# A change to a kernel

A Trainium2 kernel in raw Bass. Each change is traced through the code before it is run; then its result is given, and at the end why.

## The inputs

From the reference program:

~~~python
D_MODEL = 1024
BATCH = 1
SEQ = 512
DEPTH = 1
CHUNK = 64
EPS = 1e-6
NEG = -1e30
SWA_HEADS = 8
SWA_KV_HEADS = 2
SWA_HEAD_DIM = 64
SWA_WINDOW = 128
SWA_WINDOW_CHUNKS = SWA_WINDOW // CHUNK
MLA_HEADS = 8
MLA_Q_RANK = 256
MLA_KV_RANK = 128
MLA_NOPE_DIM = 64
MLA_ROPE_DIM = 32
MLA_V_DIM = 64
MLA_Q_BLOCK = 128
ROPE_THETA = 10000.0
SWA_Q_COLS = SWA_HEADS * SWA_HEAD_DIM
SWA_KV_COLS = SWA_KV_HEADS * SWA_HEAD_DIM
IN_COLS = SWA_Q_COLS + 2 * SWA_KV_COLS + MLA_Q_RANK + MLA_KV_RANK + MLA_ROPE_DIM
D_MIX = SWA_HEADS * SWA_HEAD_DIM + MLA_HEADS * MLA_V_DIM
PEER_HEADS = 8
PEER_N_KEYS = 128
PEER_N_EXPERTS = PEER_N_KEYS * PEER_N_KEYS
PEER_KEY_DIM = 128
PEER_TOPK = 16
PEER_TOKEN_BLOCK = 128
kernel_name = "hybrid_swa_mla_peer_adaln_block"
_drawn_inputs = setup_inputs
def setup_inputs(seed: int = 0) -> dict:
    key = jax.random.key(seed)
    ks = jax.random.split(key, 24)
    f32 = jnp.float32
    L = DEPTH
    def nrm(k, shape, scale):
        return jax.random.normal(k, shape, f32) * scale
    def gain(k, shape):
        return 1.0 + 0.05 * jax.random.normal(k, shape, f32)
    x = jax.random.normal(ks[0], (BATCH, SEQ, D_MODEL), f32)
    c = jax.random.normal(ks[1], (BATCH, D_MODEL), f32)
    positions = (jnp.arange(SEQ, dtype=jnp.int32)[None, :]
                 + jax.random.randint(ks[2], (BATCH, 1), 0, 1024, dtype=jnp.int32))
    return {
        'x': x,
        'c': c,
        'positions': positions,
        'w_ada': nrm(ks[3], (L, D_MODEL, 6 * D_MODEL), 0.5 * D_MODEL ** -0.5),
        'b_ada': nrm(ks[4], (L, 6 * D_MODEL), 0.02),
        'norm1_g': gain(ks[5], (L, D_MODEL)),
        'norm2_g': gain(ks[6], (L, D_MODEL)),
        'w_in': nrm(ks[7], (L, D_MODEL, IN_COLS), D_MODEL ** -0.5),
        'swa_q_norm': gain(ks[8], (L, SWA_HEAD_DIM)),
        'swa_k_norm': gain(ks[9], (L, SWA_HEAD_DIM)),
        'swa_sinks': nrm(ks[10], (L, SWA_HEADS), 1.0),
        'mla_q_a_norm': gain(ks[11], (L, MLA_Q_RANK)),
        'mla_kv_a_norm': gain(ks[12], (L, MLA_KV_RANK)),
        'mla_w_uq': nrm(ks[13], (L, MLA_Q_RANK, MLA_HEADS * (MLA_NOPE_DIM + MLA_ROPE_DIM)), MLA_Q_RANK ** -0.5),
        'mla_w_ukv': nrm(ks[14], (L, MLA_KV_RANK, MLA_HEADS * (MLA_NOPE_DIM + MLA_V_DIM)), MLA_KV_RANK ** -0.5),
        'mla_q_norm': gain(ks[15], (L, MLA_NOPE_DIM + MLA_ROPE_DIM)),
        'mla_k_norm': gain(ks[16], (L, MLA_NOPE_DIM + MLA_ROPE_DIM)),
        'w_out': nrm(ks[17], (L, D_MIX, D_MODEL), D_MIX ** -0.5),
        'peer_w_query': nrm(ks[18], (L, D_MODEL, PEER_HEADS * PEER_KEY_DIM), D_MODEL ** -0.5),
        'peer_sub_keys': nrm(ks[19], (L, PEER_HEADS, 2, PEER_N_KEYS, PEER_KEY_DIM // 2), (PEER_KEY_DIM // 2) ** -0.5),
        'peer_u': nrm(ks[20], (L, PEER_N_EXPERTS, D_MODEL), D_MODEL ** -0.5),
        'peer_v': nrm(ks[21], (L, PEER_N_EXPERTS, D_MODEL), PEER_HEADS ** -0.5),
    }
def setup_inputs(seed=0):
    import zlib
    import numpy as np
    out = dict(_drawn_inputs(seed))
    spreads = {}
    factors = {'norm1_g': 4.591,
     'swa_q_norm': 6.842,
     'swa_k_norm': 7.026,
     'mla_q_a_norm': 8.0,
     'mla_kv_a_norm': 4.289,
     'mla_q_norm': 8.0,
     'mla_k_norm': 8.0,
     'norm2_g': 5.47}
    for name, (base, spread) in spreads.items():
        noise = np.random.default_rng([zlib.crc32(name.encode()), seed]).standard_normal(out[name].shape)
        drawn = base * np.exp(spread * noise) if base else spread * noise
        out[name] = __import__('jax').numpy.asarray(drawn.astype(out[name].dtype))
    for name, factor in factors.items():
        out[name] = (out[name] * factor).astype(out[name].dtype)
    return out
~~~

## The kernel

This version passes the check below. Parts that the changes do not touch are left out, as marked.

~~~python
import concourse.bass as bass
from concourse import mybir
from concourse.alu_op_type import AluOpType as ALU
from contextlib import ExitStack
F32 = mybir.dt.float32
F32R = mybir.dt.float32r
I32 = mybir.dt.int32
U32 = mybir.dt.uint32
ACT = mybir.ActivationFunctionType
X = mybir.AxisListType.X
P = 128
D = 1024
T = 512
KD = D // P
# ... lines 15 to 19 left out
MH, NOPE, ROPE, VD = 8, 64, 32, 64
QK = NOPE + ROPE
# ... lines 22 to 29 left out
PH, NK, KTOP, PD = 8, 128, 16, 64
NT = NK
HB = 4
CH = 512
# ... lines 34 to 37 left out
XR = P // XT
TD = ND * P - XT
SLOTS = PH * KTOP
SU = SLOTS + SLOTS // XR
S0, SEARCH, BUILD, GP, GB = 11, 17, P // (2 * HB), 16, 4
NROWS = 7
# ... lines 44 to 50 left out
def build(nc, xT, c, positions, position_cols, w_ada, b_ada, norm1_g, norm2_g, w_in, swa_q_norm, swa_k_norm,
# ... lines 52 to 54 left out
    with ctx:
        def sem(name):
            return ctx.enter_context(nc.semaphore(name))
        BASE = 16512
        END = 229344
        def region(start, entries):
            out, at = [], start
# ... lines 62 to 69 left out
        (res, ident, ones, iota, cT, b_cols, ada, g1, g2, gs, eps, spent), at0 = region(BASE, [
            ("res", [P, KD, T], F32),
            ("ident", [P, P], F32), ("ones", [P, P], F32), ("iota", [P, P], F32),
            ("cT", [P, KD], F32), ("b_cols", [P, 6 * KD], F32), ("ada", [P, 6 * KD], F32),
            ("g1", [P, KD], F32), ("g2", [P, KD], F32), ("gs", [P, KD], F32), ("eps", [P, 1], F32), ("spent", [P, 3], F32)])
        ring, at1 = region(at0, [(f"ring{i}", [P, KD, CH], F32) for i in range(3)])
        (hT,), at2 = region(at1, [("hT", [P, KD, T], F32)])
        (oT,), _ = region(at1, [("oT", [P, KD, T], F32)])
        (m_late,), _ = region(at0, [("m_late", [P, 2, 2 * MH, QK], F32)])
        (wlo0, whi0, wlo2), _ = region(at0, [("wlo0", [P, KD, CH], F32R), ("whi0", [P, KD, CH], F32R), ("wlo2", [P, KD, CH], F32R)])
        (oTlo,), _ = region(at1, [("oTlo", [P, KD, T], F32R)])
# ... lines 81 to 96 left out
        accs = m2[:].rearrange("p a h d -> p (a h d)")[:, 1024:2048].rearrange("p (a c) -> p a c", a=2)
# ... lines 98 to 111 left out
        (qpT,), _ = region(at1, [("qpT", [P, PH, T], F32)])
        (h2hi, h2lo), at3 = region(at2, [("h2hi", [P, KD, T], F32R), ("h2lo", [P, KD, T], F32R)])
        (y_more,), _ = region(at2, [("y_more", [P, D], F32)])
        (h2T,), at_h = region(at3, [("h2T", [P, KD, T], F32)])
        (skT, rstd2), at_h = region(at_h, [("skT", [P, PH, NK], F32), ("rstd2", [P, T], F32)])
        (whi1,), _ = region(at_h, [("whi1", [P, KD, CH], F32R)])
        (oThi,), _ = region(at2, [("oThi", [P, KD, T], F32R)])
        (sout0, sout1), at_h = region(at_h, [("sout0", [P, 2 * PH, NK], F32), ("sout1", [P, 2 * PH, NK], F32)])
        (sout2,), _ = region(at0, [("sout2", [P, 2 * PH, NK], F32)])
# ... lines 121 to 132 left out
        (wS, E, Ef, E2, wg, aa, cc, spread), at_t = region(at_t, [
            ("wS", [P, P], F32), ("E", [P, SLOTS], U32), ("Ef", [P, SLOTS], F32), ("E2", [P, SU - SLOTS], U32),
            ("wg", [P, SU], F32), ("aa", [P, SU], F32), ("cc", [P, SU], F32), ("spread", [P, XT], F32)])
        at_c = max(at_t, at_a)
        at4 = at_c
        raw, at4 = region(at4, [(f"raw{b}", [P, D], F32) for b in range(3)])
        hi, at4 = region(at4, [(f"hi{b}", [P, D], F32R) for b in range(3)])
        lo, at4 = region(at4, [(f"lo{b}", [P, D], F32R) for b in range(3)])
        act_out, at4 = region(at4, [(f"act_out{b}", [P, TD], F32) for b in range(2)])
        rows, at4 = region(at4, [(f"rows{b}", [P, D], F32) for b in range(3)])
        row_res, _ = region(BASE, [(f"row_res{b}", [P, D], F32) for b in range(4)])
# ... lines 144 to 154 left out
        ps = ctx.enter_context(nc.psum_tensor("ps", [P, 8, 512], F32))
# ... lines 156 to 159 left out
        x1 = nc.dram_tensor("x1", (P, KD, T), F32).ap()
        more = nc.dram_tensor("more", (2, XT, SLOTS), F32).ap()
# ... lines 162 to 166 left out
        chunk_in = [sem(f"chunk_in{i}") for i in range(6)]
# ... lines 168 to 173 left out
        eps_ready = sem("eps_ready")
        sd1 = sem("sd1")
        ada_done = sem("ada_done")
        ada_read = sem("ada_read")
# ... lines 178 to 183 stand in the diff
        z_sb = sem("z_sb")
        z_stat = sem("z_stat")
        z_var = sem("z_var")
        z_sd = sem("z_sd")
# ... lines 188 to 244 left out
        s_in = sem("s_in")
        s_free = sem("s_free")
        eq_ready = sem("eq_ready")
        x_cols = sem("x_cols")
        x_tok_ready = sem("x_tok_ready")
        e_ready = sem("e_ready")
        x1_out = sem("x1_out")
        x1_in = sem("x1_in")
        more_ready = sem("more_ready")
        more_out = sem("more_out")
        more_in = sem("more_in")
        spread_ready = sem("spread_ready")
        row_in = [sem(f"row_in{b}") for b in range(NROWS)]
        row_used = sem("row_used")
        aa_gelu = sem("aa_gelu")
        cc_ready = sem("cc_ready")
# ... lines 261 to 266 stand in the diff
        a_out = [sem(f"a_out{b}") for b in range(2)]
        gate_in = [sem(f"gate_in{b}") for b in range(2)]
        act_back = [sem(f"act_back{b}") for b in range(4)]
        c_mul = sem("c_mul")
        c_hi = sem("c_hi")
        c_lo = sem("c_lo")
        y_ps = sem("y_ps")
        y_sb = sem("y_sb")
# ... lines 275 to 278 left out
        weights_of = {"ada": w_ada, "in": w_in, "out": w_out, "query": peer_w_query}
        chunks, slot, place, uses = [], [], {}, [0] * 6
        for kind, j, at in (("ada", 2, 0), ("ada", 3, 1), ("ada", 0, 3), ("ada", 1, 4), ("in", 1, 2), ("in", 2, 0), ("in", 0, 1),
                            ("ada", 4, 3), ("ada", 5, 4), ("ada", 8, 3), ("ada", 9, 4), ("out", 0, 2), ("out", 1, 0),
                            ("ada", 6, 5), ("ada", 7, 5), ("query", 0, 2), ("query", 1, 0), ("ada", 10, 5), ("ada", 11, 5)):
            place[kind, j] = len(chunks)
            chunks.append((kind, weights_of[kind], j, min(CH, weights_of[kind].shape[1] - j * CH)))
            slot.append((at, uses[at]))
            uses[at] += 1
        ada_order = [j for kind, _, j, _ in chunks if kind == "ada"]
        direct = [ada_order[1], ada_order[3]]
        prepared = [j for j in ada_order if j not in direct]
        def acc(j):
            return (accs_late if j in (6, 7, 10, 11) else accs)[:, prepared.index(j) % 2, :]
        def ada_at(col):
# ... lines 294 to 299 stand in the diff
        def chunk(n):
            at = slot[n][0]
            return ring[at][:] if at < 3 else spare[at - 3]
        NSMALL = 11
# ... lines 304 to 326 left out
            return q % 6 if q < 2 * TT else 6
        build_at = {p: S0 + (p - 1) * (SEARCH + BUILD) + SEARCH for p in range(1, TT)}
        search_at = {p: build_at[p] - SEARCH for p in range(1, TT)}
        search_at[0] = 0
# ... lines 331 to 337 stand in the diff
        for p in range(1, TT):
# ... lines 339 to 348 stand in the diff
            return (p - 1) * 2 * BUILD + 2 * i + half
        NGROUPS = 2 * sum(steps_of.values())
        def dense(of, k):
            return of[:, k, 0:TD]
# ... lines 353 to 358 left out
        def _(sp):
            def load_chunk(n):
                at, before = slot[n]
                if before:
                    sp.wait_ge(chunk_used[at], before)
                _, w, j, cols = chunks[n]
                sp.dma_start(chunk(n)[:, :, 0:cols],
                             w[:, j * CH:j * CH + cols].rearrange("(k p) n -> p k n", p=P)).then_inc(chunk_in[at], 16)
            sp.dma_start(cT[:], c).then_inc(c_in, 16)
            sp.dma_start(res[:], xT).then_inc(x_in, 16)
            load_chunk(0)
            load_chunk(1)
            for n in range(2, place["out", 1]):
                load_chunk(n)
            sp.wait_ge(mt_ps, 4 * TT)
            load_chunk(place["out", 1])
            sp.wait_ge(o_sb, NU)
            for n in range(place["ada", 6], place["ada", 10]):
                load_chunk(n)
            sp.wait_ge(mix_ps, KD)
# ... lines 379 to 385 stand in the diff
                sp.dma_start(raw[m % 3][:], src).then_inc(t_in[m % 3], 16)
            load_chunk(place["ada", 10])
            for m in range(2):
                load_tile(m)
            load_chunk(place["ada", 11])
            load_tile(2)
            sp.wait_ge(x1_ready, KD)
            sp.dma_start(x1, res[:]).then_inc(x1_out, 16)
            for p in range(1, TT):
                sp.wait_ge(s_copied, p + 1)
                sp.dma_start(keys[p], sout[p][:].rearrange("p a n -> p (a n)")).then_inc(s_out[p % 2], 16)
            def send_gates(p, part):
                sp.wait_ge(g_sb, p * 2 * BUILD + 2)
                part_ = slice(part * (NT // GP), (part + 1) * (NT // GP))
                sp.dma_start(gates[p - 1, :, part_, :], stage[:, part_, :]).then_inc(g_out, 16)
            def load_weights(n):
                if n >= 4:
                    sp.wait_ge(c_mul, n - 3)
                if n % GB == 0:
                    b = n // GB
                    sp.dma_start(gate[b % 2][:], gates[:, :, n:n + GB, :].rearrange("a p i t -> p a i t")).then_inc(gate_in[b % 2], 16)
                sp.wait_ge(a_out[n % 2], 16 * (n // 2 + 2))
                sp.dma_start(act_in[n % 4][:], gelus[n]).then_inc(act_back[n % 4], 16)
            for m in range(3, NT + 2):
                load_tile(m)
                for p in range(1, TT):
                    if m == (6 if p == 1 else build_at[p - 1] + 3):
                        sp.wait_ge(s_free, p)
                        sp.wait_ge(s_out[p % 2], 16 * ((p + 1) // 2))
                        sp.dma_start(s[:].rearrange("p a n -> p (a n)"), keys[p]).then_inc(s_in, 16)
# ... lines 416 to 418 left out
                if m == build_at[TT - 1] + 6:
                    sp.wait_ge(more_ready, 1)
                    sp.dma_start(more[0], Ef[P - XT:P, :]).then_inc(more_out, 16)
                    sp.dma_start(more[1], IJW[P - XT:P, 2, :, :].rearrange("p h k -> p (h k)")).then_inc(more_out, 16)
                if m == build_at[TT - 1] + 8:
                    sp.wait_ge(more_out, 32)
                    sp.dma_start(E2[:].bitcast(F32), more[0].rearrange("t (r k) -> (t r) k", r=XR)).then_inc(more_in, 16)
                    sp.dma_start(wg[:, SLOTS:SU], more[1].rearrange("t (r k) -> (t r) k", r=XR)).then_inc(more_in, 16)
                if m == tail_at + 4:
                    sp.wait_ge(oh_used, NGROUPS + 2)
                    sp.wait_ge(g_out, 16 * GP * (ND - 1))
                    for n in range(4):
                        load_weights(n)
            for n in range(NT):
                if n + 2 < NT:
# ... lines 434 to 443 stand in the diff
        def _(pool):
            nc.gpsimd.memset(eps[:], EPS).then_inc(eps_ready, 1)
            nc.gpsimd.memset(ones[:], 1.0).then_inc(const, 1)
            nc.gpsimd.iota(iota[:], pattern=[[1, P]], base=0, channel_multiplier=0,
# ... lines 448 to 452 left out
            def sum_squares(out, squares, ready, done, count):
                for k in range(1, count):
# ... lines 455 to 457 left out
                    nc.gpsimd.tensor_tensor(out, squares[:, 0, :] if k == 1 else out, squares[:, k, :], ALU.add).then_inc(done, 1)
# ... lines 459 to 467 left out
            def low_u(m):
                pool.wait_ge(t_hi, m + 1)
                nc.gpsimd.tensor_tensor(lo[m % 3][:], raw[m % 3][:], hi[m % 3][:].bitcast(F32), ALU.subtract).then_inc(u_lo, 1)
            def gather(g):
                if g == 0:
                    pool.wait_ge(e_ready, 1)
                    pool.wait_ge(x_tok_ready, 1)
                    pool.wait_ge(x1_out, 16)
                if g >= NROWS:
                    pool.wait_ge(row_used, g - NROWS + 1)
                if g == SLOTS:
                    pool.wait_ge(more_in, 32)
                table, slot_ = (u_rows, g) if g < SU else (v_rows, g - SU)
                at = E[:, slot_:slot_ + 1] if slot_ < SLOTS else E2[:, slot_ - SLOTS:slot_ - SLOTS + 1]
                nc.gpsimd.indirect_dma_start(rows[g % NROWS], None, table,
# ... lines 483 to 489 stand in the diff
                    g += 1
            while g < 2 * SU:
                gather(g)
                g += 1
        @block.scalar
        def _(act):
            steps = [0]
            def settled(ins):
                steps[0] += 1
                ins.then_inc(act_step, 1)
                act.wait_ge(act_step, steps[0])
            act.sem_inc(gelu_done, 1)
            act.sem_inc(g_sb, 2)
            for b in range(2):
                act.sem_inc(a_out[b], 16)
# ... lines 505 to 518 left out
            for k in range(KD):
                nc.scalar.activation(hT[:, k, :], res[:, k, :], ACT.Square).then_inc(sq1, 1)
            act.wait_ge(const, 1)
            act.wait_ge(ms1, 1)
# ... lines 523 to 529 stand in the diff
                nc.scalar.activation(hT[:, k, :], hT[:, k, :], ACT.Identity, bias=ada[:, k:k + 1]).then_inc(h_ready, 1)
            act.dma_start(wuq[:], mla_w_uq.rearrange("(k p) n -> p k n", p=P)).then_inc(up_in, 16)
            act.dma_start(wukv[:], mla_w_ukv).then_inc(up_in, 16)
            def copy_z(n, tt):
                q = z_order.index(n) * TT + tt
                cols = chunks[place["in", n]][3]
                act.wait_ge(z_ps, q + 1)
                dst, src = z[:, tt, n * CH:n * CH + cols], ps[:, z_bank(q), 0:cols]
# ... lines 538 to 540 left out
                nc.scalar.activation(dst, src, ACT.Copy).then_inc(z_sb, 1)
# ... lines 542 to 562 left out
            for tt in range(TT):
                act.wait_ge(zt_ps, tt + 1)
                nc.scalar.activation(kcT[:, :, tt * P:(tt + 1) * P], ps[:, tt, :].rearrange("p (g t) -> p g t", g=4),
                                     ACT.Copy).then_inc(zt_sb, 1)
            def copy_projections(tt):
# ... lines 568 to 570 left out
                nc.scalar.activation(mq[:, 512:768], ps[:, 1, 0:256], ACT.Copy).then_inc(up_sb, 1)
                act.wait_ge(up_ps, 2 * tt + 2)
                nc.scalar.activation(kvm[:, tt, :], ps[:, 2:4, :].rearrange("p a b -> p (a b)"), ACT.Copy).then_inc(up_sb, 1)
# ... lines 574 to 585 left out
            def copy_queries(tt):
                act.wait_ge(zq_ps, tt + 1)
                nc.scalar.activation(qTs[:, :, tt * P:(tt + 1) * P], ps[:, tt, :].rearrange("p (g t) -> p g t", g=SG),
                                     ACT.Copy).then_inc(zq_sb, 1)
# ... lines 590 to 623 left out
            def exponentials(u):
                kind, b, _, _ = units[u]
# ... lines 626 to 637 left out
            def copy_pt(u):
                kind, b, _, _ = units[u]
# ... lines 640 to 643 left out
                nc.scalar.activation(pt[:, u % 2, slots_, :], ps[:, 4 + u % 2, :].rearrange("p (s q) -> p s q", q=P)[:, slots_, :],
                                     ACT.Copy).then_inc(pt_sb, 1)
            exponentials(0)
            whi, n = parts["out", 0][0], place["out", 0]
            for u in range(NU):
# ... lines 649 to 651 left out
                if u == 16:
                    act.wait_ge(chunk_in[slot[n][0]], 16 * (slot[n][1] + 1))
# ... lines 654 to 660 left out
                if 24 <= u < 24 + KD // 2:
                    nc.scalar.activation(oThi[:, u - 24, :], oT[:, u - 24, :], ACT.Copy).then_inc(o_hi, 1)
            def high_w(key):
                n = place[key]
                act.wait_ge(chunk_in[slot[n][0]], 16 * (slot[n][1] + 1))
                nc.scalar.activation(parts[key][0][:], chunk(n), ACT.Copy).then_inc(w_hi, 1)
            act.wait_ge(o_sb, NU)
            for k in range(KD // 2, KD):
                nc.scalar.activation(oThi[:, k, :], oT[:, k, :], ACT.Copy).then_inc(o_hi, 1)
            high_w(("out", 1))
            nc.scalar.activation(spent[:, 1:2], eps[:], ACT.Sqrt)
            for k in range(KD):
                act.wait_ge(x1_ready, k + 1)
                nc.scalar.activation(h2T[:, k, :], res[:, k, :], ACT.Square).then_inc(sq2, 1)
# ... lines 675 to 685 left out
            for h in range(PH):
                act.wait_ge(qp_ps, h + 1)
                nc.scalar.activation(qpT[:, h, :], ps[:, h % 4, :], ACT.Copy).then_inc(qp_sb, 1)
            def high(m):
# ... lines 690 to 692 left out
                elif m >= NT + 3:
                    act.wait_ge(y_ps, m - NT - 2)
                nc.scalar.activation(hi[m % 3][:], raw[m % 3][:], ACT.Copy).then_inc(t_hi, 1)
# ... lines 696 to 709 left out
            act.sem_inc(gelu_done, 1)
            def gelu(n):
                act.wait_ge(a_ps, n + 1)
                act.wait_ge(a_out[n % 2], 16 * (n // 2 + 1))
                nc.scalar.activation(act_out[n % 2][:], ps[:, DOT_BANKS[n % 2], 0:TD], ACT.Gelu).then_inc(gelu_done, 1)
                act.wait_ge(gelu_done, n + 3)
                act.dma_start(gelus[n], act_out[n % 2][:]).then_inc(a_out[n % 2], 16)
            def weigh_one_hot(p, i, half):
# ... lines 718 to 721 left out
                for t in range(HB):
                    col = (2 * i + half) * HB + t
                    last = nc.scalar.activation(ohW[half][:, t, :], eqI[:, half, t, :], ACT.Copy, scale=wS[:, col:col + 1])
                last.then_inc(ohw_ready, 1)
            def copy_gates(p, i, half):
                q, col = group(p, i, half), (2 * i + half) * HB
                act.wait_ge(oh_used, q + 3)
                nc.scalar.activation(stage[:, :, col:col + HB],
                                     ps[:, 2 + half, :].rearrange("p (t i) -> p i t", t=HB), ACT.Copy).then_inc(g_sb, 1)
# ... lines 731 to 733 left out
            def high_c(n):
                act.wait_ge(c_mul, n + 1)
                if n >= 4:
                    act.wait_ge(y_ps, n - 3)
                nc.scalar.activation(chi[n % 4][:], cf[n % 2][:], ACT.Copy).then_inc(c_hi, 1)
            high(2)
            for n in range(NT):
                if n >= 1:
                    high(n + 2)
                if n in building:
# ... lines 744 to 749 left out
                    if i == 0 and p >= 2:
                        act.wait_ge(g_out, 16 * GP * (p - 1))
                    for half in range(2):
                        copy_gates(p, i, half)
# ... lines 754 to 760 stand in the diff
                for p in range(TT):
                    if n == search_at[p] + (9 if p == 0 else 14):
                        weights(p)
            for n in range(NT):
# ... lines 765 to 769 left out
        def _(pe):
            def arrived(n):
                at, before = slot[n]
                pe.wait_ge(chunk_in[at], 16 * (before + 1))
            def modulation(j):
                order = prepared.index(j)
                pe.wait_ge(acc_done, order + 1)
                for q in range(CH // P):
                    col = j * (CH // P) + q
                    last = nc.tensor.matmul(ada_at(col), acc(j)[:, q * P:(q + 1) * P],
                                            ones[:, 0:1], start=True, stop=True)
                last.then_inc(ada_done, 1)
            def modulation_row(j):
# ... lines 783 to 795 stand in the diff
            pe.sem_inc(oh_used, 2)
            pe.wait_ge(const, 3)
            pe.wait_ge(c_in, 16)
            pe.wait_ge(sq1_sum, KD - 1)
            nc.tensor.matmul(ps[:, 6, :], ones[:], rstd1, start=True, stop=True).then_inc(ms1, 1)
# ... lines 801 to 806 left out
            def z_tile(n, tt):
                at = place["in", n]
                q = z_order.index(n) * TT + tt
                if tt == 0:
                    arrived(at)
# ... lines 812 to 815 left out
                cols = chunks[at][3]
# ... lines 817 to 824 left out
                if tt == TT - 1:
                    pe.wait_ge(z_ps, q + 1)
                    pe.sem_inc(chunk_used[slot[at][0]], 1)
# ... lines 828 to 846 left out
            def project(tt):
                cols = slice(tt * P, (tt + 1) * P)
# ... lines 849 to 898 left out
            def transposes(u):
                kind, b, _, _ = units[u]
# ... lines 901 to 964 left out
            pe.sem_inc(chunk_used[slot[place["out", 0]][0]], 1)
# ... lines 966 to 973 left out
            pe.sem_inc(chunk_used[slot[place["out", 1]][0]], 1)
# ... lines 975 to 977 left out
            nc.tensor.matmul(ps[:, 5, :], ones[:], h2T[:, KD - 1, :], start=False, stop=True).then_inc(ms2, 1)
# ... lines 979 to 982 left out
            pe.sem_inc(chunk_used[slot[place["query", 0]][0]], 1)
# ... lines 984 to 991 left out
            pe.sem_inc(chunk_used[slot[place["query", 1]][0]], 1)
# ... lines 993 to 1009 left out
            def turn_tokens(part, done):
# ... lines 1011 to 1013 left out
                else:
                    pe.wait_ge(row_used, SLOTS)
                for k in range(KD):
                    cols = slice(k * P, (k + 1) * P)
# ... lines 1018 to 1024 stand in the diff
                    cols = slice(k * P, (k + 1) * P)
                    nc.tensor.matmul(out, hi[n % 3][:, cols], dense(h2hi, k), start=(k == 0), stop=False)
                    nc.tensor.matmul(out, hi[n % 3][:, cols], dense(h2lo, k), start=False, stop=False)
                    last = nc.tensor.matmul(out, lo[n % 3][:, cols], dense(h2hi, k), start=False, stop=(k == KD - 1))
# ... lines 1029 to 1057 left out
            def mix(n):
# ... lines 1059 to 1063 left out
                for d in (1, 2, 3, 6, 7, 4, 5, 0) if n == 0 else range(KD):
                    if n == 0 and d == 7:
                        pe.wait_ge(gelu_done, NT + 1)
                    if n == 0 and d == 4:
                        pe.wait_ge(row_used, SU)
                    if n == 0 and d == 0:
                        pe.wait_ge(gelu_done, NT + 2)
                    cols = slice(d * P, (d + 1) * P)
                    out = ps[:, d, 0:TD]
                    nc.tensor.matmul(out, hi[m % 3][:, cols], chi[n % 4][:], start=(n == 0), stop=False)
                    nc.tensor.matmul(out, hi[m % 3][:, cols], clo[n % 4][:], start=False, stop=False)
                    last = nc.tensor.matmul(out, lo[m % 3][:, cols], chi[n % 4][:], start=False, stop=False)
                last.then_inc(y_ps, 1)
            for n in range(NT - 2):
# ... lines 1078 to 1084 stand in the diff
                    m = NT + n
# ... lines 1086 to 1092 stand in the diff
                nc.tensor.matmul(ps[:, d, TD:ND * P], y_more[:, cols], spread[:], start=True, stop=True).then_inc(y_ps, 1)
        @block.vector
        def _(dve):
            steps = [0]
            def settled(ins):
                steps[0] += 1
                ins.then_inc(dve_step, 1)
                dve.wait_ge(dve_step, steps[0])
            tt_ = nc.vector.tensor_tensor
# ... lines 1102 to 1104 left out
            def modulate(j):
                n = place["ada", j]
                order = prepared.index(j)
                at, before = slot[n]
                dve.wait_ge(chunk_in[at], 16 * (before + 1))
                if order >= 2:
                    dve.wait_ge(ada_done, ada_order.index(prepared[order - 2]) + 1)
                sums = acc(j)
                settled(nc.vector.tensor_scalar(sums, chunk(n)[:, 0, :], cT[:, 0:1], None, ALU.mult))
                for k in range(1, KD):
                    settled(nc.vector.scalar_tensor_tensor(out=sums, in0=chunk(n)[:, k, :], scalar=cT[:, k:k + 1],
                                                           in1=sums, op0=ALU.mult, op1=ALU.add))
                dve.sem_inc(chunk_used[at], 1)
                dve.sem_inc(acc_done, 1)
            def modulation(piece, chunks_done):
                dve.wait_ge(ada_done, chunks_done)
                cols = slice(piece * KD, (piece + 1) * KD)
                settled(tt_(ada[:, cols], ps[:, 3, cols] if piece == 0 else ada_ps[:, cols], b_cols[:, cols], ALU.add))
            dve.wait_ge(c_in, 16)
# ... lines 1124 to 1129 stand in the diff
                                                   op0=ALU.add, op1=ALU.mult))
            for k in range(KD):
                nc.vector.scalar_tensor_tensor(out=hT[:, k, :], in0=res[:, k, :], scalar=gs[:, k:k + 1], in1=rstd1,
                                               op0=ALU.mult, op1=ALU.mult).then_inc(h_scaled, 1)
                if k == 5:
                    modulation(0, 4)
                    dve.sem_inc(shift_ready, 1)
# ... lines 1137 to 1139 left out
            tt_(g_mla[0:QK, 0:1], g_mla[0:QK, 0:1], g_mla[0:QK, 1:2], ALU.mult)
            settled(tt_(g_swa[:, 0, :], g_swa[:, 0, :], g_swa[:, SH, :], ALU.mult))
# ... lines 1142 to 1178 left out
            nc.vector.tensor_scalar(rz[:, :, SH:10], ss[:, :, SH:10], 1.0 / SD, EPS, ALU.mult, ALU.add).then_inc(z_var, 1)
# ... lines 1180 to 1190 left out
            def sum_queries(tt):
                dve.wait_ge(zq_stat, tt + 1)
                nc.vector.tensor_reduce(ss[:, tt, 0:SH], zsq_q.rearrange("p (h d) -> p h d", d=SD), X, ALU.add).then_inc(zq_summed, 1)
                dve.wait_ge(zq_summed, tt + 1)
                nc.vector.tensor_scalar(rz[:, tt, 0:SH], ss[:, tt, 0:SH], 1.0 / SD, EPS, ALU.mult, ALU.add).then_inc(z_var, 1)
            dve.wait_ge(trig_ready, 1)
            def rope(tt):
# ... lines 1198 to 1201 left out
                x1, x2 = m[:, :, NOPE:NOPE + 16], m[:, :, NOPE + 16:QK]
# ... lines 1203 to 1210 left out
                tt_(x2, t2, t0, ALU.add).then_inc(m_roped, 1)
            def sum_heads(tt):
                dve.wait_ge(m_sq, tt + 1)
                settled(nc.vector.tensor_reduce(mss[:], msq, X, ALU.add))
                nc.vector.tensor_scalar(mrz[:], mss[:], 1.0 / QK, EPS, ALU.mult, ALU.add).then_inc(m_var, 1)
            def norm_heads(tt):
# ... lines 1217 to 1219 left out
                tt_(m, m, mrz[:].unsqueeze(2).to_broadcast([P, 2 * MH, QK]), ALU.mult).then_inc(m_ready, 1)
            def norm_queries(tt):
# ... lines 1222 to 1224 left out
                tt_(zh, zh, rz[:, tt, 0:SH].unsqueeze(2).to_broadcast([P, SH, SD]), ALU.mult).then_inc(zqn_ready, 1)
# ... lines 1226 to 1263 left out
            def scale_probs(u):
                kind, b, _, _ = units[u]
# ... lines 1266 to 1273 left out
            def copy_out(u):
                kind, b, sub, j0 = units[u]
                dve.wait_ge(o_ps, u + 1)
                cols = slice(b * P, (b + 1) * P)
# ... lines 1278 to 1292 left out
            def low_w(key, count):
                dve.wait_ge(w_hi, count)
                whi, wlo = parts[key]
                tt_(wlo[:], chunk(place[key]), whi[:].bitcast(F32), ALU.subtract).then_inc(w_split, 1)
# ... lines 1297 to 1306 left out
            for m in range(KD):
                dve.wait_ge(mix_ps, m + 1)
                nc.vector.scalar_tensor_tensor(out=res[:, m, :], in0=ps[:, m % 4, :], scalar=ada[:, 2 * KD + m:2 * KD + m + 1],
                                               in1=res[:, m, :], op0=ALU.mult, op1=ALU.add).then_inc(x1_ready, 1)
# ... lines 1311 to 1316 left out
            def low_h2(k):
                dve.wait_ge(h2_hi, k + 1)
                nc.vector.scalar_tensor_tensor(out=h2lo[:, k, :], in0=h2T[:, k, :],
                                               scalar=ada[:, 3 * KD + k:3 * KD + k + 1],
                                               in1=h2hi[:, k, :].bitcast(F32), op0=ALU.add, op1=ALU.subtract).then_inc(h2_split, 1)
# ... lines 1322 to 1331 left out
            dve.sem_inc(ada_read, 1)
# ... lines 1333 to 1353 left out
            def row_dot(g):
                if g == SLOTS:
                    dve.wait_ge(x_tok_ready, 2)
                dve.wait_ge(row_in[g % NROWS], 16 * (g // NROWS + 1))
                row = rows[g % NROWS]
                nc.vector.scalar_tensor_tensor(out=row, in0=row, scalar=1.0, in1=x_tok, op0=ALU.mult, op1=ALU.mult,
                                               accum_out=aa[:, g:g + 1]).then_inc(row_used, 1)
            def search(p, pause):
# ... lines 1362 to 1366 left out
                dve.sem_inc(s_free, 1)
# ... lines 1368 to 1381 left out
                tt_(eW[:], best[:], best[:, :, 0:1].to_broadcast([P, PH, KTOP]), ALU.subtract).then_inc(best_ready, 1)
# ... lines 1383 to 1406 left out
            def one_hot(p, i, half):
                q, col = group(p, i, half), (2 * i + half) * HB
# ... lines 1409 to 1423 left out
            nc.vector.tensor_reduce(spread[:], ident[:].rearrange("p (t r) -> p t r", r=XR), X, ALU.add).then_inc(spread_ready, 1)
# ... lines 1425 to 1448 left out
            def weigh(n):
# ... lines 1450 to 1460 left out
                tt_(c[:, sent:TD], a[:, sent:TD], stage[:, n, 0:TD - sent], ALU.mult).then_inc(c_mul, 1)
            def low_c(n):
                dve.wait_ge(c_hi, n + 1)
                tt_(clo[n % 4][:], cf[n % 2][:], chi[n % 4][:].bitcast(F32), ALU.subtract).then_inc(c_lo, 1)
            def low_v(n):
                m = NT + n
                dve.wait_ge(t_hi, m + 1)
                tt_(lo[m % 3][:], raw[m % 3][:], hi[m % 3][:].bitcast(F32), ALU.subtract).then_inc(v_lo, 1)
            def row_sum(n):
                g = SU + n
                dve.wait_ge(row_in[g % NROWS], 16 * (g // NROWS + 1))
                dve.wait_ge(cc_ready, 1)
                if n == SLOTS:
                    dve.wait_ge(a_ps, NT)
                row, y = rows[g % NROWS], y_tok if n < SLOTS else y_more
                if n in (0, SLOTS):
                    nc.vector.tensor_scalar(y[:], row, cc[:, n:n + 1], None, ALU.mult).then_inc(row_used, 1)
                else:
                    dve.wait_ge(row_used, g)
                    nc.vector.scalar_tensor_tensor(out=y[:], in0=row, scalar=cc[:, n:n + 1], in1=y[:],
                                                   op0=ALU.mult, op1=ALU.add).then_inc(row_used, 1)
            dve.wait_ge(oh_used, NGROUPS + 2)
# ... lines 1483 to 1492 stand in the diff
            weigh(2)
            low_c(1)
            low_v(0)
            low_c(2)
            low_v(1)
            for n in range(NT):
                if n + 3 < NT:
                    weigh(n + 3)
                if n + 2 < NT:
# ... lines 1502 to 1513 stand in the diff
    import numpy as np
    import concourse.bacc as bacc
    from concourse.bass_utils import run_bass_kernel_spmd as run
    a = {n: np.asarray(v) for n, v in inputs.items()}
    def cols(v):
        return np.ascontiguousarray(v.reshape(-1, P).T)
    sent = {
        "xT": np.ascontiguousarray(a["x"][0].T.reshape(KD, P, T).transpose(1, 0, 2)),
        "c": cols(a["c"][0]),
        "positions": np.ascontiguousarray(a["positions"][0]),
        "position_cols": cols(a["positions"][0]),
        "w_ada": a["w_ada"][0], "b_ada": cols(a["b_ada"][0]),
        "norm1_g": cols(a["norm1_g"][0]), "norm2_g": cols(a["norm2_g"][0]),
# ... lines 1527 to 1546 left out
~~~

## The check

Each version is built for the chip and then run in the instruction-level simulator with its race detector on. The run must end, and the outputs must be finite and agree with the reference within bounds. A version can fail by a data race, a semaphore race, a deadlock, NaN or inf, wrong values, a read of memory that it has not written, or a refusal by the build. The simulator fills memory that was never written with NaN and refuses most reads of bytes that still belong to an earlier tile. The race detector takes semaphore waits and drains, with what follows from them, as order. Queue order serves between TensorE's matmuls and transposes, except in the row-tile case below; on another engine it does not order a compute instruction's write after an earlier compute instruction's read, whatever the distance. It also counts as data races, when nothing orders them, two engines on one PSUM bank and 32-partition quadrant, reads included; two matmuls from different row tiles of one tiling mode into one bank and quadrant; and two Pool instructions in which different Q7 cores both read or both write the same 16 partitions, the cores being counted from each operand's start partition. A wait on an engine's compute instruction covers its earlier compute instructions. Most reads of SBUF or PSUM bytes last written under another tensor's name are refused, padding included.

## Change 1, to the kernel above

~~~diff
--- before.py
+++ after.py
@@ -178,6 +178,7 @@
         ada_row = sem("ada_row")
         ada_row_sb = sem("ada_row_sb")
         shift_ready = sem("shift_ready")
+        half_done = sem("half_done")
         h_scaled = sem("h_scaled")
         h_ready = sem("h_ready")
         z_ps = sem("z_ps")
@@ -261,6 +262,7 @@
         t_in = [sem(f"t_in{b}") for b in range(3)]
         t_hi = sem("t_hi")
         u_lo = sem("u_lo")
+        own_lo = sem("own_lo")
         v_lo = sem("v_lo")
         a_ps = sem("a_ps")
         gelu_done = sem("gelu_done")
@@ -294,6 +296,8 @@
             return ps[:, 3, col:col + 1] if col < KD else ada_ps[:, col:col + 1]
         def row_ps(j):
             return ps[0:1, 4 + direct.index(j), :]
+        def row_cols(j):
+            return CH if j == direct[0] else CH // 2
         def ada_rows(j):
             at = T * (1 + direct.index(j))
             return pb[:].rearrange("p a j k -> p (a j k)")[0:1, at:at + CH]
@@ -331,7 +335,7 @@
         steps_of = {p: BUILD if p < TT - 1 else BUILD - XT // (2 * HB) for p in range(1, TT)}
         tail_at = build_at[TT - 1] + steps_of[TT - 1]
         building = {build_at[p] + i: (p, i) for p in range(1, TT) for i in range(steps_of[p])}
-        FILL, PAUSES, MORE = {1: 12, 2: 10, 3: 10}, 15, 4
+        FILL, PAUSES, EARLY, LAST = {1: 9, 2: 11, 3: 12}, 15, 4, NT - 4
         def products(i):
             return 3 if i % 5 == 3 else 2
         row_step = []
@@ -339,10 +343,17 @@
             row_step += [search_at[p] + 1 + j * PAUSES // FILL[p] for j in range(FILL[p])]
             row_step += [build_at[p] + i for i in range(steps_of[p]) for _ in range(products(i))]
         assert len(row_step) >= SLOTS
-        sums_at = [n for n in range(NT) for _ in range(2 if n % MORE == MORE - 1 else 1)][:SU]
-        more_at = tail_at + 3 + (SU - SLOTS) // 2
-        row_step = row_step[:SLOTS] + [tail_at + 2 + j // 2 for j in range(SU - SLOTS)] + [NT + n for n in sums_at]
+        sums_at = [j * LAST // (SU - EARLY) for j in range(SU - EARLY)]
+        more_at = tail_at + 2 + (SU - SLOTS) // 2
+        row_step = row_step[:SLOTS] + [tail_at + 2 + j // 2 for j in range(SU - SLOTS)] + \
+            [more_at + 1 + j // 2 for j in range(EARLY)] + [NT + n for n in sums_at]
         assert len(row_step) == 2 * SU
+        own_low = [tail_at + 4 + 3 * j for j in range(5)]
+        def low_done(m):
+            mine = sum(o <= m for o in own_low)
+            return (own_lo, mine) if m in own_low else (u_lo, m + 1 - mine)
+        D_LAST = tuple(range(KD // 2, KD)) + tuple(range(KD // 2))
+        assert [(2 * SU - j) % NROWS for j in (7, 6)] == [5, 6]
         x_tok = ps[:, 4:6, :].rearrange("p a c -> p (a c)")
         v_rows = v_tiles.rearrange("n p d -> (n p) d")
         def group(p, i, half):
@@ -379,7 +390,7 @@
             sp.dma_start(skT[:], sub_keys).then_inc(sk_in, 16)
             def load_tile(m):
                 if 3 <= m < NT + 3:
-                    sp.wait_ge(u_lo, m - 2)
+                    sp.wait_ge(*low_done(m - 3))
                 elif m >= NT + 3:
                     sp.wait_ge(v_lo, m - NT - 2)
                 src = u_tiles[m] if m < NT else v_tiles[m - NT]
@@ -434,10 +445,13 @@
                     load_tile(NT + n + 2)
                 if n + 4 < NT:
                     load_weights(n + 4)
+            sp.wait_ge(x1_out, 16)
+            sp.wait_ge(row_used, 2 * SU - 5)
+            sp.dma_start(res[:, KD // 2:KD, :], x1[:, KD // 2:KD, :]).then_inc(x1_in, 16)
             sp.wait_ge(row_used, 2 * SU)
-            sp.dma_start(res[:], x1).then_inc(x1_in, 16)
-            for d in range(KD):
-                sp.wait_ge(y_sb, d + 1)
+            sp.dma_start(res[:, 0:KD // 2, :], x1[:, 0:KD // 2, :]).then_inc(x1_in, 16)
+            for i, d in enumerate(D_LAST):
+                sp.wait_ge(y_sb, i + 1)
                 sp.dma_start(outT[d], res[:, d, :]).then_inc(out_done, 16)
             sp.wait_ge(out_done, 16 * KD)
         @block.gpsimd
@@ -483,7 +497,8 @@
                                              bass.IndirectOffsetOnAxis(ap=at, axis=0)).then_inc(row_in[g % NROWS], 16)
             g = 0
             for m in range(NT):
-                low_u(m)
+                if m not in own_low:
+                    low_u(m)
                 most = g + (1 if m < build_at[1] else 3)
                 while g < min(2 * SU, most) and (row_step[g - NROWS] <= m - 2 if g >= NROWS else m >= S0 + 3 + g):
                     gather(g)
@@ -523,7 +538,7 @@
             nc.scalar.activation(rstd1, ps[:, 6, :], ACT.Sqrt, bias=eps[:], scale=1.0 / D).then_inc(sd1, 1)
             for j in direct:
                 act.wait_ge(ada_row, direct.index(j) + 1)
-                nc.scalar.activation(ada_rows(j), row_ps(j), ACT.Copy).then_inc(ada_row_sb, 1)
+                nc.scalar.activation(ada_rows(j)[:, 0:row_cols(j)], row_ps(j)[:, 0:row_cols(j)], ACT.Copy).then_inc(ada_row_sb, 1)
             act.wait_ge(shift_ready, 1)
             for k in range(KD):
                 act.wait_ge(h_scaled, k + 1)
@@ -754,7 +769,7 @@
                     continue
                 if n == more_at:
                     act.wait_ge(row_used, SU)
-                    nc.scalar.activation(cc[:], aa[:], ACT.Gelu).then_inc(aa_gelu, 1)
+                    nc.scalar.activation(ps[:, 1, 0:SU], aa[:], ACT.Gelu).then_inc(aa_gelu, 1)
                 if n >= NT - 3:
                     high_c(n - (NT - 3))
                 gelu(n)
@@ -783,13 +798,17 @@
                 n = place["ada", j]
                 arrived(n)
                 for k in range(KD):
-                    last = nc.tensor.matmul(row_ps(j), cT[:, k:k + 1], chunk(n)[:, k, :], start=(k == 0), stop=(k == KD - 1))
+                    last = nc.tensor.matmul(row_ps(j)[:, 0:row_cols(j)], cT[:, k:k + 1], chunk(n)[:, k, 0:row_cols(j)],
+                                            start=(k == 0), stop=(k == KD - 1))
                 last.then_inc(ada_row, 1)
             def modulation_turned(j):
+                if row_cols(j) < CH:
+                    pe.wait_ge(half_done, 1)
+                for q in range(row_cols(j) // P, CH // P):
+                    nc.tensor.matmul(ada_at(j * (CH // P) + q), accs[:, 0, q * P:(q + 1) * P], ones[:, 0:1], start=True, stop=True)
                 pe.wait_ge(ada_row_sb, direct.index(j) + 1)
-                for q in range(CH // P):
-                    col = j * (CH // P) + q
-                    last = nc.tensor.matmul(ada_at(col), ada_rows(j)[:, q * P:(q + 1) * P], ones[0:1, 0:1],
+                for q in range(row_cols(j) // P):
+                    last = nc.tensor.matmul(ada_at(j * (CH // P) + q), ada_rows(j)[:, q * P:(q + 1) * P], ones[0:1, 0:1],
                                             start=True, stop=True)
                 last.then_inc(ada_done, 1)
                 pe.sem_inc(chunk_used[slot[place["ada", j]][0]], 1)
@@ -1018,7 +1037,7 @@
                     last = nc.tensor.transpose(x_tok[:, cols], part[:, cols], ident[:])
                 last.then_inc(x_tok_ready, 1)
             def dot(n):
-                pe.wait_ge(u_lo, n + 1)
+                pe.wait_ge(*low_done(n))
                 pe.wait_ge(gelu_done, n + 1)
                 out = ps[:, DOT_BANKS[n % 2], 0:TD]
                 for k in range(KD):
@@ -1078,7 +1097,7 @@
                 mix(n)
             pe.wait_ge(v_lo, NT)
             pe.wait_ge(c_lo, NT)
-            for d in range(KD):
+            for d in D_LAST:
                 cols = slice(d * P, (d + 1) * P)
                 out = ps[:, d, 0:TD]
                 for n in range(NT - 2, NT):
@@ -1086,7 +1105,7 @@
                     nc.tensor.matmul(out, hi[m % 3][:, cols], chi[n % 4][:], start=False, stop=False)
                     nc.tensor.matmul(out, hi[m % 3][:, cols], clo[n % 4][:], start=False, stop=False)
                     nc.tensor.matmul(out, lo[m % 3][:, cols], chi[n % 4][:], start=False, stop=(n == NT - 1))
-                if d == 0:
+                if d == D_LAST[0]:
                     pe.wait_ge(row_used, 2 * SU)
                     pe.wait_ge(spread_ready, 1)
                 nc.tensor.transpose(ps[:, d, ND * P:T], y_tok[:, cols], ident[:])
@@ -1124,6 +1143,19 @@
             modulate(prepared[0])
             reverse(rstd1, sd1)
             modulate(prepared[1])
+            def modulate_half(j):
+                n = place["ada", j]
+                at, before = slot[n]
+                cols = slice(row_cols(j), CH)
+                dve.wait_ge(chunk_in[at], 16 * (before + 1))
+                dve.wait_ge(ada_done, 1)
+                sums = accs[:, 0, cols]
+                settled(nc.vector.tensor_scalar(sums, chunk(n)[:, 0, cols], cT[:, 0:1], None, ALU.mult))
+                for k in range(1, KD):
+                    settled(nc.vector.scalar_tensor_tensor(out=sums, in0=chunk(n)[:, k, cols], scalar=cT[:, k:k + 1],
+                                                           in1=sums, op0=ALU.mult, op1=ALU.add))
+                dve.sem_inc(half_done, 1)
+            modulate_half(direct[1])
             dve.wait_ge(small_in, 16 * NSMALL)
             modulation(1, 2)
             settled(nc.vector.scalar_tensor_tensor(out=gs[:], in0=ada[:, KD:2 * KD], scalar=1.0, in1=g1[:],
@@ -1483,10 +1515,16 @@
             tt_(y_tok[:].rearrange("p (k t r) -> p k t r", k=KD, r=XR), gathered_more(h2hi).bitcast(F32), gathered_more(h2lo).bitcast(F32), ALU.add)\
                 .then_inc(x_cols, 1)
             for g in range(SLOTS, SU):
+                m = tail_at + 3 + (g - SLOTS) // 2
+                if (g - SLOTS) % 2 == 0 and m in own_low:
+                    dve.wait_ge(t_hi, m + 1)
+                    tt_(lo[m % 3][:], raw[m % 3][:], hi[m % 3][:].bitcast(F32), ALU.subtract).then_inc(own_lo, 1)
                 row_dot(g)
             dve.wait_ge(aa_gelu, 1)
             dve.wait_ge(more_in, 32)
-            tt_(cc[:], cc[:], wg[:], ALU.mult).then_inc(cc_ready, 1)
+            tt_(cc[:], ps[:, 1, 0:SU], wg[:], ALU.mult).then_inc(cc_ready, 1)
+            for n in range(EARLY):
+                row_sum(n)
             weigh(0)
             weigh(1)
             low_c(0)
@@ -1502,12 +1540,13 @@
                     low_v(n + 2)
                 for j, at in enumerate(sums_at):
                     if at == n:
-                        row_sum(j)
+                        row_sum(EARLY + j)
                 if n + 3 < NT:
                     low_c(n + 3)
-            dve.wait_ge(x1_in, 16)
-            for d in range(KD):
-                dve.wait_ge(y_ps, NT - 2 + d + 1)
+            for i, d in enumerate(D_LAST):
+                if i % (KD // 2) == 0:
+                    dve.wait_ge(x1_in, 16 * (1 + i // (KD // 2)))
+                dve.wait_ge(y_ps, NT - 2 + i + 1)
                 nc.vector.scalar_tensor_tensor(out=res[:, d, :], in0=ps[:, d, :], scalar=ada[:, 5 * KD + d:5 * KD + d + 1],
                                                in1=res[:, d, :], op0=ALU.mult, op1=ALU.add).then_inc(y_sb, 1)
 def kernel(**inputs):
~~~

### Trace

1. Hunks in order.
   - New semaphores `half_done` and `own_lo`.
   - `row_cols(j)`: 512 columns for `direct[0]`, 256 for `direct[1]`.
   - `FILL`, `sums_at`, `more_at`, `row_step`, `own_low`, `low_done`, `D_LAST`: new schedule and an assert.
   - SP: `load_tile` waits on `low_done(m - 3)`. The reload of `res` becomes two DMAs on `x1_in`, and the stores follow `D_LAST`.
   - Pool skips `low_u` for `own_low`.
   - ACT: shorter `ada_rows` copy; the gelu of `aa` goes to PSUM bank 1.
   - PE: half-width row product; two columns come from `accs[:, 0]`; `dot` waits on `low_done`; the last banks follow `D_LAST`.
   - DVE: `modulate_half`, five `lo` tiles, `cc` from bank 1, four early row sums, split waits on `x1_in`.

2. Constants. The assert needs 2·SU ≡ 5 mod 7. XT = 32 gives XR = 4 and SU = 128 + 32 = 160, and 320 mod 7 = 5. Then `build_at` is 28, 61, 94. `steps_of` is 16, 16, 12, `tail_at` = 106 and `more_at` = 106 + 2 + 16 = 124. Row steps: fills 9 + 11 + 12 = 32, builds 35 + 35 + 26 = 96, total 128. The full list is 128 + 32 + 4 + 156 = 320 = 2·SU. Both asserts hold with XT = 32.

3. `modulate_half`. `ada_order` begins 2, 3, 0, 1, so `direct` = [3, 1] and `prepared` = [2, 0, 4, ...]. Is `accs[:, 0]` still being read? It held chunk 2, and `dve.wait_ge(ada_done, 1)` covers that read. Columns 256:512 are written; PE reads q = 2, 3 after `half_done`, and q = 0, 1 come from the 256 copied row values. Could `modulate(4)` overwrite too early? `modulation(0, 4)` waits for `ada_done` 4, which chunk 1's last matmul gives, and no printed call to `modulate` comes between `modulate_half` and it. `settled` covers each read of `sums` after its write. The chunk is released after `half_done`. This closes.

4. Bank 3 now gets K=128 and K=1 matmuls for chunk 1. Each is a single `start=True` product in its own column. Clearing the bits leaves data, as the Trainium skill says of PSUM, and nothing accumulates there. `modulation(1, 2)` reads `ada_ps`, not bank 3. This closes.

5. `own_low` = 110, 113, 116, 119, 122. The DVE loop visits m = 109 + (g − 128)/2 at even offsets, so 109 to 124, and all five occur. `low_done(111)` is (`u_lo`, 112 − 1 = 111), which is Pool's count without tile 110. `low_done(127)` is `u_lo` 123, the final total. The counts agree.

6. Could own tiles deadlock? Tile 110 is made at g = 130, after dots 128 and 129 and `t_hi` 111. ACT reaches `high(110)` at n = 108, before `dot(110)` is needed. Tile 113 needs `load_tile(113)`, which waits for `own_lo` 1; DVE has given that before g = 136. Gather 135 is allowed at m = 110, since `row_step[128]` = 108. Tile 122 at g = 154 needs gathers up to 153, allowed by m = 119. Where PE does the second `turn_tokens` is left out. The printed schedule shows no cycle.

7. Does `lo[m % 3]` overwrite something PE reads? The matching wait inside `high` is left out (lines 690 to 692). DVE uses the same `t_hi` wait that Pool used, and `dot` and `load_tile` wait on `own_lo`. The printed lines show no new gap.

8. Bank 1. ACT at n = 124 first does `high(126)`, then waits `row_used` 160, whose dots need gathers up to 159 (m = 122) and `t_hi` 123. ACT is not waiting on its own future. ACT writes 160 fp32 words to bank 1, and DVE reads them after `aa_gelu` with one PSUM input, which is legal. `dot` uses two banks that `mix(0)` guards, 7 and 0. The first `mix(0)` write goes to bank 1; its waits are left out, but `chi` and `clo` of n = 0 are made only after the `cc` read on DVE. This closes as far as printed.

9. Early row sums, g = 160 to 163. Gather 163 is allowed at m = 124 by `row_step[156]` = 122 and needs `row_used` 157, given by dots. `y_tok` was read by PE for the second tokens; `row_dot(128)` waits `x_tok_ready` 2. Gather 168 at m = 127 needs `row_used` 162 after Pool's last `low_u`. No cycle.

10. Reload, bytes. `row_res` 2 and 3 lie under `res[:, 4:8]` and are `rows[5]` and `rows[6]`. Their last users are g = 313 and 314, and `row_used` 315 = 2·SU − 5 covers both. The remaining five, g = 315 to 319, use slots 0 to 4, and 3 and 4 lie under `res[:, 0:4]`; that DMA waits 320. The source is covered by `x1_out`. The destinations are safe.

11. Reload, semaphore. SP does
   `sp.dma_start(res[:, KD // 2:KD, :], ...).then_inc(x1_in, 16)`, then `sp.wait_ge(row_used, 2 * SU)`, then `sp.dma_start(res[:, 0:KD // 2, :], ...).then_inc(x1_in, 16)`.
   DVE at i = 0 waits `x1_in` ≥ 16 and reads `res[:, 4]`; at i = 4 it waits ≥ 32. Must the first 16 be the first DMA's? Between the two issues SP waits only for `row_used` 320. Those five row sums depend on gathers and earlier sums, never on `x1_in`. Both DMAs can be in flight, for example 12 increments from the first and 4 from the second, and 16 is then met with part of `res[:, 4:8]` missing. The Trainium skill (DMA: Bandwidth & Descriptors) says this of two in-flight DMAs sharing one semaphore, and that completion is not FIFO per issuing engine.

12. Does anything later close it? PE's `d == D_LAST[0]` waits `row_used` 320, so the DVE read may come after both are issued. No wait names `x1_in` except DVE's. Before the change one DMA made all 16 increments. The stores on `s_out[1]` for p = 1 and p = 3 look similar, with the code behind `s_copied` left out, so how strictly such pairs are judged stays a little uncertain.

13. Final order. PE, DVE and SP all use `D_LAST`: `y_ps` reaches NT − 2 + i + 1 for the i-th bank, and `y_sb` counts i + 1. This agrees.

14. Weighing. Schedule, space of `rows`, bank 1, `own_lo` and the half modulation close on printed lines. The one open fault is `x1_in` ≥ 16, which increments of either reload DMA can meet. The forecast is a semaphore race there; the same gap would leave the read of `res[:, 4]` unordered with its DMA.

Verdict before the run: it fails with a semaphore race (chance of passing: 30 in 100).

### Result

The version failed with a semaphore race.

~~~text
SemaphoreRace: DVE (I-18815) waits for semaphore $201 x1_in >= 16, which can be met by SP (I-1227) (incremented it to 16) and also by SP (I-1229) (incremented it to 32): on hardware the wait may pass after either.
~~~

## Trying a fix

Step 11 found this. The message's `x1_in >= 16` is DVE's wait at `i` = 0; SP I-1227 (to 16) reloads `res[:, 4:8]`, and I-1229 (to 32) reloads `res[:, 0:4]`. The second issue must follow the first's full count; one SP wait supplies that without another semaphore.

~~~diff
--- before.py
+++ after.py
@@ -450,4 +450,5 @@
             sp.dma_start(res[:, KD // 2:KD, :], x1[:, KD // 2:KD, :]).then_inc(x1_in, 16)
             sp.wait_ge(row_used, 2 * SU)
+            sp.wait_ge(x1_in, 16)
             sp.dma_start(res[:, 0:KD // 2, :], x1[:, 0:KD // 2, :]).then_inc(x1_in, 16)
             for i, d in enumerate(D_LAST):
~~~

With the SP wait, every increment of the second reload is ordered after the 16 that DVE's first wait counts, so 16 means the upper half has landed and 32 means both. The first reload depends on nothing behind the new wait, so no cycle arises, and no space or semaphore is added. The remaining risk is a second fault that the race hid, in bank 1 or the new schedule, where guards are left out. Chance of passing: 86 in 100.

The patched version passed the check.

The run confirms that the SP wait removes the reported race and that the check finds no other; the patched version was not run on a chip. It cures the fault but adds more order than DVE's reads need, giving up the overlap of the two reloads. "The second issue must follow the first's full count" holds only while both share `x1_in` and DVE's first wait asks for 16 of it; a semaphore for each half would also do, and would keep the overlap.

## Why change 1 failed

The deciding rule is in the Trainium skill's page on DMA bandwidth and descriptors: a DMA's 16 counts come from engines that finish independently, so two DMAs in flight on one semaphore can fill each other's count. Before the change, one reload made all 16. A chip can be harmed too: DVE may read part of `res[:, KD // 2:KD, :]` before x1 has landed, and the late write could also cover a result. Not run on a chip.

The trace in hindsight. The forecast was right, and by the real cause: step 11 decided it, and step 12 rightly found no other printed wait on `x1_in`. The result settles step 12's doubt about this pair. The pair on `s_out[1]` is unchanged in the patched version, so its pass shows that the check accepts that pair; the order that makes it safe rests on left-out lines. Step 2 took XT = 32 without a printed definition, though the new assert and XR = P // XT fit it. Steps 6, 7 and 8 rested in part on left-out lines; the patched version keeps those parts unchanged, which clears them for the checker only.

To carry over. When one DMA is split in two that raise the same semaphore, check whether the second can be issued before the first has completed. If so, a wait for the first 16 does not show that the first one's data landed: give each DMA its own semaphore, or let every reader wait for the total of both, or issue the second after a wait for the first one's full count, which gives up their overlap.
